# A change to a kernel

A Trainium2 kernel in raw Bass. Each change is traced through the code before it is run; then its result is given, and at the end why.

## The inputs

From the reference program:

~~~python
D_MODEL = 1024
BATCH = 1
SEQ = 256
DEPTH = 2
HEAD_DIM = 64
HEADS_PER_GROUP = 8
DILATION_GROUPS = ((128, 1), (512, 4), (2048, 16))
N_GROUPS = len(DILATION_GROUPS)
ATTN_WIDTH = N_GROUPS * HEADS_PER_GROUP * HEAD_DIM
ATTN_OUT_WIDTH = HEADS_PER_GROUP * HEAD_DIM
CONV_CH = D_MODEL
CONV_WIDTH = 31
D_FF = ((8 * D_MODEL // 3 + 255) // 256) * 256
IN_WIDTH = 3 * ATTN_WIDTH + 2 * CONV_CH + 2 * D_MODEL
ROPE_THETA = 10000.0
Q_BLOCK = 128
EPS = 1e-6
NEG = -1e30
RNN_WIDTH = 1024
RNN_BLOCKS = 16
RNN_CONV = 4
LRU_C = 8.0
NSA_HEADS = 16
NSA_KV_HEADS = 4
GQA_REP = NSA_HEADS // NSA_KV_HEADS
CMP_BLOCK = 32
CMP_STRIDE = 16
CMP_HIDDEN = 128
SLC_BLOCK = 64
SLC_TOPK = 4
WINDOW = 256
Q_CHUNK = 64
FORCE_BONUS = 1.0e4
ROPE_THETA_2 = 500000.0
ROPE_DIM = HEAD_DIM // 4
SC_WIDTH = D_MODEL
SC_CONV = 3
D_FF_2 = 2816
FFN_CONV = 3
NEG_2 = -1e30
AB_SPLITS = (RNN_WIDTH, RNN_WIDTH, NSA_HEADS * HEAD_DIM) + (NSA_KV_HEADS * HEAD_DIM,) * 6 + (3 * NSA_HEADS,)
def setup_inputs(seed=0):
    out = dict(first_inputs(seed))
    for name, value in second_inputs(seed + 1).items():
        if name != "x":
            out[name + "_2"] = value
    return out
def setup_inputs(seed=0):
    import zlib
    import numpy as np
    out = dict(_drawn_inputs(seed))
    spreads = {}
    factors = {'ffn1_norm': 2.679,
     'mix_norm': 3.199,
     'q_norm': 8.0,
     'k_norm': 8.0,
     'conv_ln_g': 2.694,
     'ffn2_norm': 3.201,
     'norm_ffn_post_2': 3.105,
     'lru_b_r_2': 8.0,
     'lru_b_i_2': 8.0,
     'cmp_pe_k_2': 45.493,
     'cmp_pe_v_2': 8.0,
     'sc_conv_b_2': 6.031,
     'ffn_conv_b_2': 3.492}
    for name, (base, spread) in spreads.items():
        noise = np.random.default_rng([zlib.crc32(name.encode()), seed]).standard_normal(out[name].shape)
        drawn = base * np.exp(spread * noise) if base else spread * noise
        out[name] = __import__('jax').numpy.asarray(drawn.astype(out[name].dtype))
    for name, factor in factors.items():
        out[name] = (out[name] * factor).astype(out[name].dtype)
    return out
~~~

## The kernel

This version passes the check below. Parts that the changes do not touch are left out, as marked.

~~~python
import math
from contextlib import ExitStack
import numpy as np
import concourse.bass as bass
from concourse import mybir
ALU = mybir.AluOpType
ACT = mybir.ActivationFunctionType
F32 = mybir.dt.float32
F32R = mybir.dt.float32r
X_AXIS = mybir.AxisListType.X
P = 128
D_MODEL = 1024
SEQ = 256
DEPTH = 2
KT = D_MODEL // P
TT = SEQ // P
D_FF = 2816
FT = D_FF // P
# ... lines 19 to 22 left out
QT = GROUPS * GT
# ... lines 24 to 36 left out
HALF_BLOCK = CMP_STRIDE // 2
# ... lines 38 to 49 left out
class Count:
    def __init__(self):
        self.count, self.now, self.per, self.before = {}, None, {}, {}
    def next(self, sem, k=1):
        self.count[sem.name] = n = self.count.get(sem.name, 0) + k
        return n if self.now is None else self.now * self.per[sem.name] + n
    def last(self, sem):
        return self.count[sem.name]
    def skip(self, sem, k):
        self.count[sem.name] = self.count.get(sem.name, 0) + k
    def turn(self, i, per):
        self.now, self.per = i, {sem.name: k for sem, k in per}
        self.before = {name: self.count.get(name, 0) for name in self.per}
# ... lines 63 to 68 left out
def vector_columns():
    at, n = {}, 0
    for l in range(DEPTH):
        for name, width in (("ffn1_norm", KT), ("mix_norm", KT), ("ffn2_norm", KT), ("final_norm", KT),
# ... lines 73 to 76 left out
                            ("ffn_post", KT), ("ffn_conv_w", FT * SHORT_TAPS), ("ffn_conv_b", FT)):
# ... lines 78 to 87 left out
for _name, _width in (("mean_all", P), ("one", 1), ("eps", 1), ("eps_sq", 1),
# ... lines 89 to 99 left out
def shape_tables():
# ... lines 101 to 103 left out
    t["mean_all"] = np.full((P, P), 1.0 / D_MODEL)
# ... lines 105 to 125 left out
    half = HD // 8
# ... lines 127 to 147 left out
    t["eps"] = np.full((P, 1), EPS)
    t["eps_sq"] = np.full((P, 1), EPS * EPS)
    return np.concatenate([t[n] for n in TABLES], 1).astype(np.float32)
def build(nc, x_in, weights, vecs_in, tables_in, bv_in, mod_in, out):
    with ExitStack() as ctx:
        def sb(name, *shape, dt=F32):
            return ctx.enter_context(nc.sbuf_tensor(name, [P, *shape], dt))
        def sem(name):
            return ctx.enter_context(nc.semaphore(name))
        x = sb("x", KT, SEQ)
        work = sb("work", KT, SEQ)
        work_row = work[:, :, :].rearrange("p k t -> p (k t)")
# ... lines 160 to 183 left out
        tiny = sb("tiny", 8, KT)
# ... lines 185 to 254 left out
        def half(b, k):
            return bank[b][:, k * SEQ:(k + 1) * SEQ]
        def two(ap):
            return ap.rearrange("p (a b) -> p a b", a=2)
        def tab(name):
            at, width = TABLES[name]
            return tabs[:, at:at + width]
        def vec(name, l, k=0, width=1):
            at = VEC[name, l] + k
            return vecs[:, at:at + width]
        def rows(ap, n):
            return ap[:, None, :].broadcast_to([P, n, ap.shape[-1]])
        def cols(ap, n):
            return ap[:, :, None].broadcast_to([P, ap.shape[1], n])
        def compression_operand(kind):
            name = ("pe_k", "pe_v")[kind]
            for t in range(2):
                at = t * (HALF_BLOCK + P)
                pe = vec(name, 0, t * HALF_BLOCK, HALF_BLOCK)
                yield lambda h, at=at: h[:, :, at:at + HALF_BLOCK], rows(pe, NSA_KV)
            yield lambda h: h[:, :, HALF_BLOCK:HALF_BLOCK + P], kcs[:, kind, :, 0:SEQ:2]
        norm_tab_loaded = sem("norm_tables_loaded")
        x_loaded = sem("x_and_first_norm_factors_loaded")
        vecs_loaded = sem("vectors_loaded")
        tabs_loaded = sem("other_tables_loaded")
        w_full = [sem(f"weight_tile_full{i}") for i in range(RAW)]
        hi_ready = sem("weight_high_parts_ready")
        lo_ready = [sem(f"weight_low_part_ready{i}") for i in range(SPLIT)]
        w_used = sem("weight_tiles_used")
        pair_full = sem("pair_in_psum")
        pair_free = [sem(f"pair_bank_free{i}") for i in range(2)]
        dve_link = sem("dve_result_written")
# ... lines 287 to 292 stand in the diff
        h_ready = sem("normed_tile_ready")
        x_ready = sem("x_tiles_updated")
        y_pair = sem("mixer_output_pair_taken")
        y_down = sem("ffn_output_bank_taken")
        gate_ready = sem("activated_gate_ready")
        gate_copied = sem("gate_tile_copied")
        gate_convolved = sem("gate_tile_convolved")
        hid_ready = sem("hidden_tile_ready")
        down_full = sem("down_bank_full")
        v_bias_full = sem("v_bias_loaded")
        high_ready = sem("high_part_ready")
        h_high = sem("normed_tile_high_part_ready")
        hm_full = sem("head_mean_in_psum")
        hm_root = sem("head_root_ready")
# ... lines 307 to 376 left out
        cpt_ready = sem("compressed_probabilities_turned_ready")
        co_full = sem("compressed_output_in_psum")
        co_free = sem("compressed_output_taken")
        y2_ready = sem("nsa_rows_ready")
        yfm_full = sem("nsa_turned_in_psum")
        yfm_ready = sem("nsa_turned_ready")
        bgv_ready = sem("short_conv_gated")
        out_ready = sem("output_ready")
        out_done = sem("output_stored")
        block = ctx.enter_context(nc.Block())
        N_TILES = weights.shape[0]
        units = TT * GH
        nsa_units = TT * NSA_HEADS
        @block.sync
        def _(sp):
            w = Count()
            sp.dma_start(tabs[:, 0:NORM_TAB], tables_in[:, 0:NORM_TAB]).then_inc(norm_tab_loaded, 16)
            sp.dma_start(x[:, :, :], x_in).then_inc(x_loaded, 16)
            sp.dma_start(vecs[:, 0:KT], vecs_in[:, 0:KT]).then_inc(x_loaded, 16)
            for n in range(RAW):
                sp.dma_start(w_raw[:, n, :], weights[n]).then_inc(w_full[n], 16)
                if n == SPLIT - 1:
                    sp.dma_start(vecs[:, KT:], vecs_in[:, KT:]).then_inc(vecs_loaded, 16)
                    sp.dma_start(tabs[:, NORM_TAB:], tables_in[:, NORM_TAB:]).then_inc(tabs_loaded, 16)
            whole = N_TILES // RAW
            with sp.Fori(1, whole) as i:
                for n in range(RAW):
                    sp.wait_ge(lo_ready[n % SPLIT], i * (RAW // SPLIT) + (n // SPLIT + 1 - RAW // SPLIT))
                    tile = weights[bass.ds(i * RAW + n, 1)].rearrange("a p w -> (a p) w")
                    sp.dma_start(w_raw[:, n, :], tile).then_inc(w_full[n], 16)
            for n in range(whole * RAW, N_TILES):
                sp.wait_ge(lo_ready[n % SPLIT], (n - RAW) // SPLIT + 1)
                sp.dma_start(w_raw[:, n % RAW, :], weights[n]).then_inc(w_full[n % RAW], 16)
            for k in range(0, KT, 2):
                sp.wait_ge(out_ready, w.next(out_ready))
                sp.dma_start(out[:, k:k + 2, :], x[:, k:k + 2, :]).then_inc(out_done, 16)
            sp.wait_ge(out_done, w.next(out_done, 16 * KT // 2))
# ... lines 414 to 434 left out
        def _(pe):
# ... lines 436 to 439 left out
            def mm(o, lhs, rhs, start=True, stop=True, sig=None, share=False):
                ins = pe.matmul(o, lhs, rhs, start=start, stop=stop, skip_group_check=share)
                if sig is not None:
                    ins.then_inc(sig, 1)
                elif state["release"]:
                    ins.then_inc(w_used, 1)
                    state["release"] = False
                return ins
# ... lines 448 to 455 left out
            def product(o, n, k, hi, lo, first, last, sig=None, share=False):
                at = slice(k * P, k * P + P)
                mm(o, w_hi[:, n, at], hi, first, False, share=share)
                mm(o, w_hi[:, n, at], lo, False, False, share=share)
                mm(o, w_lo[:, n, at], hi, False, last, sig, share)
            def pair_bank(frees="pair"):
                k = state["pair"] % 2
                if owed[k] is not None:
# ... lines 464 to 474 left out
            def column(o, each=None, sig=None, order=range(KT), hi=normed_hi, lo=normed_lo):
                n = slot()
                for k, kt in enumerate(order):
                    if each is not None:
# ... lines 479 to 482 left out
            def normed_pair(b):
                tiles = [slot(), slot()]
                for kt in range(KT):
                    pe.wait_ge(h_high, w.next(h_high))
                    at = slice(kt * P, kt * P + P)
                    for c, n in enumerate(tiles):
                        mm(half(b, c), w_hi[:, n, at], h_hi[:, kt, :], (c, kt) == (0, 0), False, share=True)
                        mm(half(b, c), w_lo[:, n, at], h_hi[:, kt, :], False, False, share=True)
                for c, n in enumerate(tiles):
                    for kt in range(KT):
                        if c == 0:
                            pe.wait_ge(h_ready, w.next(h_ready))
                        mm(half(b, c), w_hi[:, n, kt * P:kt * P + P], h_lo[:, kt, :], False, kt == KT - 1,
                           pair_full if c and kt == KT - 1 else None, share=True)
                    slot_done()
            def late_pair(b, each, early, hi, lo):
                tiles = [slot(), slot()]
                for kt in range(early):
                    pe.wait_ge(each, w.next(each))
                    for c, n in enumerate(tiles):
                        product(half(b, c), n, kt, hi(kt), lo(kt), (c, kt) == (0, 0), False, share=True)
                for c, n in enumerate(tiles):
                    for kt in range(early, KT):
                        if c == 0:
                            pe.wait_ge(each, w.next(each))
                        product(half(b, c), n, kt, hi(kt), lo(kt), False, kt == KT - 1,
                                pair_full if c and kt == KT - 1 else None, share=True)
                    slot_done()
            def column_pair(each=None, frees="pair", order=range(KT), between=None, hi=normed_hi, lo=normed_lo):
                b = pair_bank(frees)
                if each is h_ready:
                    normed_pair(b)
                    return
                column(half(b, 0), each, order=order, hi=hi, lo=lo)
                if between is not None:
                    between()
                column(half(b, 1), sig=pair_full, order=order, hi=hi, lo=lo)
            def keep_busy(count, o=half(0, 0)):
# ... lines 521 to 530 stand in the diff
                    pe.wait_ge(pair_mean_ready, w.next(pair_mean_ready))
                for kt in range(KT):
                    pe.wait_ge(sq_ready, w.next(sq_ready))
                    mm(half(6, 0), pair_mean[:, l, kt:kt + 1].broadcast_to([P, P]), work[:, kt, :], kt == 0, kt == KT - 1,
                       stat_full if kt == KT - 1 else None)
                for kt in range(KT):
                    mm(half(3, 0), tab("mean_all"), work[:, kt, :], kt == 0, kt == KT - 1, square_used)
            def ffn(mod=False, first=None):
                def down(j, par, last=False):
                    n = slot()
                    pe.wait_ge(hid_ready, w.next(hid_ready))
                    for m in range(KT):
                        product(half(m // 2, m % 2), n, m, hid_hi[:, par, :], hid_lo[:, par, :],
                                j == 0 and m % 2 == 0, last, down_full if last and m % 2 else None, share=True)
                    slot_done()
                column_pair(h_ready, None)
                if first is not None:
                    first()
                column_pair(None, None)
                down(0, 0)
                t0, p0 = state["tile"], state["pair"]
# ... lines 552 to 561 left out
                state["tile"], state["pair"] = t0 + 3 * (FT - 2), p0 + FT - 2
                down(FT - 1, (FT - 1) % 2, last=True)
            def token_product(o, tok, kt, n, at, first, last, sig=None):
                mm(o, h_hi[:, kt, tok], w_hi[:, n, at], first, False, share=True)
                mm(o, h_lo[:, kt, tok], w_hi[:, n, at], False, False, share=True)
                mm(o, h_hi[:, kt, tok], w_lo[:, n, at], False, last, sig, share=True)
# ... lines 568 to 587 left out
            def turn(o, src, sig=None):
                ins = pe.transpose(o, src, tab("identity"))
                if sig is not None:
                    ins.then_inc(sig, 1)
            def first_mixer(l):
# ... lines 593 to 596 left out
                def qk_stats(i):
# ... lines 598 to 600 left out
                    for c in range(2):
                        for qt in range(TT):
                            at = 4 * TT * (i % 2) + (c * TT + qt) * 2
                            mm(bank[2][:, at:at + 2], sq_buf[:, i % 2, c * SEQ + qt * P:c * SEQ + (qt + 1) * P],
                               tab("mean_head")[:, 0:P:HD], sig=hm_full if (c, qt) == (1, TT - 1) else None)
                def spread_roots(i):
# ... lines 607 to 609 left out
                    for c in range(2):
                        for qt in range(TT):
                            for par in range(2):
                                at = (c * TT + qt) * 2 + par
                                mm(bank[6][par * HD:(par + 1) * HD, (c * TT + qt) * P:(c * TT + qt + 1) * P],
                                   head_roots[:, i % 2, at:at + 1].broadcast_to([P, HD]), tab("identity"),
# ... lines 616 to 628 left out
                def scores(u):
# ... lines 630 to 633 left out
                    for g in range(GROUPS):
                        k0, k1 = (0, SEQ) if g == 0 else (qt * P, (qt + 1) * P)
                        at = 0 if g == 0 else SEQ + (g - 1) * P
                        mm(bank[u % 2][:, at:at + k1 - k0],
# ... lines 638 to 644 left out
                def values(u):
                    hd, qt = u // TT, u % TT
                    pe.wait_ge(pt_ready, w.next(pt_ready))
                    for b, (tt, g) in enumerate(((0, 0), (1, 0), (qt, 1), (qt, 2))):
                        mm(bank[6 + qt][:, hd * HD:(hd + 1) * HD], probs_t[:, u % 2, b * P:(b + 1) * P],
# ... lines 650 to 665 left out
                for kt in range(KT):
                    mm(half(0, 0), tab("mean_all"), conv[:, kt, :], kt == 0, kt == KT - 1,
# ... lines 668 to 674 left out
                for kt in range(KT):
                    if kt % (KT // 2) == 0:
                        pe.wait_ge(csq_ready, w.next(csq_ready))
                    mm(half(1, 0), tab("mean_all"), work[:, kt, :], kt == 0, kt == KT - 1,
# ... lines 679 to 695 left out
            def mod_cols():
# ... lines 697 to 700 left out
                for m in range(KT):
                    mm(bank[7][:, m:m + 1], mod_sum[:, part % 2, m * P:(m + 1) * P], tab("one"),
                       sig=mod_col_full if m == KT - 1 else None)
                state["release"] = release
            def recurrent_nsa_mixer():
# ... lines 706 to 710 left out
                for kind in range(2):
                    for g in range(NSA_KV):
                        mm(half(2 * kind + g // 2, g % 2), tab(f"dup{g % 2}"),
# ... lines 714 to 717 left out
                def q_rotated(i):
                    if i >= 2:
                        pe.wait_ge(qrot_free, w.next(qrot_free))
                    mm(bank[6 + i % 2][:, :], tab("rot16"), qn[:, 2 * i:2 * i + 2, :].rearrange("p a b -> p (a b)"),
                       sig=qrot_full)
                def k_rotated(kind):
                    for g in range(NSA_KV):
                        src = zk[:, kind, (g // 2) * SEQ:(g // 2 + 1) * SEQ]
                        mm(half(g // 2, g % 2), tab(f"dup{g % 2}"), src)
                        mm(half(2 + g // 2, g % 2), tab(f"rotdup{g % 2}"), src,
# ... lines 728 to 757 left out
                for kind in range(2):
                    pe.wait_ge(kcs_split, w.next(kcs_split))
                    for t in range(2):
                        n = slot()
                        at = kind * SEQ + t * NSA_KV
                        for k in range(KT):
                            first = t * 2 * HALF_BLOCK + k
                            pairs = slice(first, first + HALF_BLOCK * N_CMP + 1, HALF_BLOCK)
# ... lines 766 to 773 left out
                mm(bank[6][:, 0:NSA_KV * N_CMP], vec("wk2", 0, 0, P), hk)
                pe.wait_ge(hrep_ready, w.next(hrep_ready))
                for g in range(NSA_KV):
                    mm(bank[6][:, HD + g * HD:HD + (g + 1) * HD], hrep[:, g].rearrange("p a b -> p (a b)"),
# ... lines 778 to 783 left out
                for qt in range(TT):
                    for par in range(2):
                        for k in range(NSA_HEADS // 2):
                            hd = 2 * k + par
                            g, p0 = hd // NSA_REP, HD * par
                            mm(bank[par][:, k * CMP_ROOM:k * CMP_ROOM + N_CMP], q_half(qn, hd, qt),
# ... lines 790 to 800 left out
                    for g in range(NSA_KV):
                        mm(half(6 + g // 2, g % 2), pct[:, g * P:(g + 1) * P],
                           v4[:, g].rearrange("p a b -> p (a b)"), sig=co_full if g == NSA_KV - 1 else None)
                pe.wait_ge(co_free, w.next(co_free))
                def scores(u):
# ... lines 806 to 809 left out
                    for br in range(2):
                        mm(bank[u % 2][:, br * length:(br + 1) * length], q_half(qr, hd, qt),
# ... lines 812 to 818 left out
                def values(u):
# ... lines 820 to 825 left out
                    for br in range(2):
                        for kt in range(qt + 1):
                            at = (r * 2 + br) * HD
                            mm(bank[6 + lot % 2][:, at:at + HD],
# ... lines 830 to 888 left out
        def _(act):
# ... lines 890 to 894 left out
            def lam_exponential():
                act.wait_ge(lam_ready, w.next(lam_ready))
                act_f(tiny[:, 1, :], tiny[:, 0, :], ACT.Exp, scale=-1.0).then_inc(lam_exp, 1)
# ... lines 898 to 902 left out
                        act.wait_ge(w_used, w.next(w_used))
                    act_f(w_hi[:, n % SPLIT, :], w_raw[:, n % RAW, :], ACT.Copy).then_inc(hi_ready, 1)
                    state["split"] += 1
            def next_pair(tiles=2, wait=True):
                state["tile"] += tiles
                high_parts(state["tile"] + 1)
                if wait:
                    act.wait_ge(pair_full, w.next(pair_full))
                else:
                    w.skip(pair_full, 1)
                b = UP + state["pair"] % 2
                state["pair"] += 1
                return b, pair_free[b - UP]
            def squares(src, ready, tiles=None):
                for kt in range(KT):
                    if kt % 2 == 0 and ready is not None:
                        act.wait_ge(ready, w.next(ready))
                    act_f(work[:, kt, :], src[:, kt, :], ACT.Square).then_inc(sq_ready, 1)
                if tiles is not None:
                    high_parts(tiles)
                act.wait_ge(stat_full, w.next(stat_full))
                act_f(rinv[:, :], half(6, 0), ACT.Sqrt, bias=tab("eps")).then_inc(root_ready, 1)
                high_parts(state["tile"] + 2)
            def norm(ready, shift, tiles=None):
                squares(x, ready, tiles)
                for kt in range(KT):
                    act.wait_ge(scaled, w.next(scaled))
                    act_f(h_hi[:, kt, :], work[:, kt, :], ACT.Identity,
                          bias=shift[:, kt:kt + 1] if shift is not None else 0.0).then_inc(h_high, 1)
                w.skip(h_ready, KT)
            def norm_pair(shift, o):
                for kt in range(KT):
                    if kt % 2 == 0:
                        act.wait_ge(x_ready, w.next(x_ready))
                    act_f(work[:, kt, :], x[:, kt, :], ACT.Square).then_inc(sq_ready, 1)
                act.wait_ge(stat_full, w.next(stat_full))
                act_f(rinv[:, :], half(6, 0), ACT.Sqrt, bias=tab("eps_sq")).then_inc(root_ready, 1)
                high_parts(state["tile"] + 2)
                for kt in range(KT):
                    act.wait_ge(scaled, w.next(scaled))
                    act_f(h_hi[:, kt, :], work[:, kt, :], ACT.Identity,
                          bias=shift[:, kt:kt + 1] if shift is not None else 0.0).then_inc(h_high, 1)
                w.skip(h_ready, KT)
                act.wait_ge(h_ready, w.last(h_ready))
                act.wait_ge(square_used, w.next(square_used, KT))
                act_f(o, half(3, 0), ACT.Sqrt, bias=tab("eps")).then_inc(root_ready, 1)
# ... lines 949 to 952 left out
            def ffn_steps(step):
                t0 = state["tile"]
                high_parts(t0 + 2)
                with act.Fori(0, FT // 2 - 1) as i:
                    w.turn(i, [(pair_full, 2), (gate_convolved, 2 * (step is conv_step)), (w_used, 6)]
                           + [(s, 16) for s in w_full])
                    for j in range(2):
                        step(j, t0 + 3 * j)
                        high_parts(t0 + 3 * j + 5)
                w.turned(FT // 2 - 1)
                state["split"] += 3 * (FT - 4)
                for j in range(FT - 2, FT):
                    step(j % 2, t0 + 3 * j)
                    high_parts(min(t0 + 3 * j + 5, t0 + 3 * FT + 1))
                state["tile"], state["pair"] = t0 + 3 * FT, state["pair"] + FT
# ... lines 968 to 986 left out
            def first_mixer(l):
                norm(x_ready, None)
# ... lines 989 to 995 left out
                def head_root(i):
                    act.wait_ge(hm_full, w.next(hm_full))
                    act_f(head_roots[:, i % 2, :], bank[2][:, 4 * TT * (i % 2):4 * TT * (i % 2 + 1)], ACT.Sqrt,
                          bias=tab("eps")).then_inc(hm_root, 1)
# ... lines 1000 to 1014 left out
                w.skip(qk_ready, 2)
# ... lines 1016 to 1040 left out
                def conv_silu(kt):
                    act.wait_ge(cnorm, w.next(cnorm))
                    act_f(work[:, kt, :].rearrange("p (h a l) -> p h a l", h=2, l=2),
# ... lines 1044 to 1050 left out
                for k in range(0, KT, KT // 2):
                    act.wait_ge(centred, w.next(centred))
                    act_f(work[:, k:k + KT // 2, :], conv[:, k:k + KT // 2, :], ACT.Square).then_inc(csq_ready, 1)
# ... lines 1054 to 1060 left out
                act_f(rinv[:, :], half(1, 0), ACT.Sqrt, bias=tab("eps")).then_inc(croot, 1)
                gate_pair(UNIT_GATES // 2 + 1)
                high_parts(state["tile"] + 2)
                for i in range(KT // 2):
# ... lines 1065 to 1067 left out
                    for kt in (2 * i, 2 * i + 1):
                        act.wait_ge(csilu, w.next(csilu))
                        act_f(h_hi[:, kt, :], work[:, kt, :], ACT.Copy).then_inc(high_ready, 1)
# ... lines 1071 to 1082 left out
            def recurrent_nsa_mixer():
# ... lines 1084 to 1087 left out
                for k in range(0, KT, 4):
                    ins = act_f(x[:, k:k + 4, :], work[:, k:k + 4, :], ACT.Copy)
# ... lines 1090 to 1097 left out
                for kind in range(2):
                    if kind:
# ... lines 1100 to 1102 left out
                        act_f(hb[:, 0:1], tab("one"), ACT.Sigmoid)
# ... lines 1104 to 1124 left out
                for m in range(KT):
                    ins = act_f(a_exp[:, m, :], th[:, m, :], ACT.Exp, scale=tiny[:, 0, m:m + 1])
# ... lines 1127 to 1136 left out
                act_f(amp, th, ACT.Sqrt, scale=-1.0).then_inc(amp_ready, 1)
# ... lines 1138 to 1152 left out
                for kind in range(2):
                    ins = act_f(tiny[:, 6, kind:kind + 1], bank[3][:, kind * SEQ:kind * SEQ + 1], ACT.Copy)
                ins.then_inc(act_link, 1)
                act.wait_ge(act_link, w.next(act_link))
                for kind in range(2):
                    at = kind * SEQ + (N_CMP + 1) * NSA_KV
                    ins = act_f(hb[:, kind:kind + 1], bank[3][:, at:at + 1], ACT.Identity,
                                bias=tiny[:, 6, kind:kind + 1])
# ... lines 1161 to 1198 left out
                    act.wait_ge(yfm_full, w.next(yfm_full))
                    act_f(h_hi[:, 4 * (b % 2):4 * (b % 2) + 4, (b // 2) * P:(b // 2 + 1) * P],
                          bank[b][:, :].rearrange("p (k t) -> p k t", k=4), ACT.Copy).then_inc(high_ready, 1)
                for i in range(KT // 2):
                    next_pair(wait=False)
                state["pair"] += 1
            def short_conv_mixer():
                for m in range(KT):
                    b, _ = next_pair()
                    act_f(gate_a[:, m % 2, :], half(b, 0), ACT.Copy).then_inc(gate_copied, 1)
                for i in range(KT // 2):
                    next_pair(wait=i == KT // 2 - 1)
                split_high(vconv, vc_sum)
                for i in range(KT // 2):
                    next_pair(wait=False)
            act.wait_ge(norm_tab_loaded, w.next(norm_tab_loaded, 16))
            act.wait_ge(x_loaded, w.next(x_loaded, 32))
            for l in range(DEPTH):
                if l == 0:
                    norm(None, None, 0)
                    act.wait_ge(vecs_loaded, w.next(vecs_loaded, 16))
                    first_vectors()
                ffn_steps(plain_step)
                first_mixer(l)
                norm(res_pair, None)
                ffn_steps(plain_step)
                if l == DEPTH - 1:
                    act.wait_ge(mod_ready, w.next(mod_ready, MOD_PARTS))
                norm_pair(*((modv[:, 0, 0, :], gate_a[:, 0, :]) if l == DEPTH - 1 else (None, work[:, 0, :])))
            for l in range(DEPTH):
                if l:
                    act.wait_ge(mod_ready, w.next(mod_ready, MOD_PARTS))
                    norm(x_ready, modv[:, l, 0, :])
                recurrent_nsa_mixer() if l == 0 else short_conv_mixer()
                squares(y, y_pair)
                norm(x_ready, modv[:, l, 3, :])
# ... lines 1235 to 1237 left out
        def _(dve):
# ... lines 1239 to 1241 left out
            def first_vectors():
# ... lines 1243 to 1251 left out
                v.scalar_tensor_tensor(tiny[:, 0, :], lam, -1.0, lam, ALU.mult, ALU.max).then_inc(lam_ready, 1)
            def lam_vectors():
                lam = vec("lam", 0, 0, KT)
                v.tensor_scalar(tiny[:, 5, :], lam, -1.0, 0.0, ALU.mult, ALU.max).then_inc(dve_link, 1)
                dve.wait_ge(dve_link, w.next(dve_link))
                dve.wait_ge(lam_exp, w.next(lam_exp))
                e, s, q, r = tiny[:, 1, :], tiny[:, 2, :], tiny[:, 3, :], tiny[:, 4, :]
# ... lines 1259 to 1273 left out
                v.scalar_tensor_tensor(r, r, 2.0, tiny[:, 5, :], ALU.mult, ALU.add).then_inc(dve_link, 1)
                dve.wait_ge(dve_link, w.next(dve_link))
                v.tensor_scalar(tiny[:, 0, :], r, -8.0, None, ALU.mult)
# ... lines 1277 to 1279 left out
            def low_parts(upto):
                while state["split"] <= min(upto, N_TILES - 1):
                    n = state["split"]
                    dve.wait_ge(hi_ready, w.next(hi_ready))
                    v.tensor_tensor(w_lo[:, n % SPLIT, :], w_raw[:, n % RAW, :],
                                    w_hi[:, n % SPLIT, :].bitcast(F32), ALU.subtract
                                    ).then_inc(lo_ready[n % SPLIT], 1)
                    state["split"] += 1
            def advance(tiles=2):
                state["tile"] += tiles
                low_parts(state["tile"] + 1)
            def next_pair(tiles=2, wait=True):
                advance(tiles)
                if wait:
                    dve.wait_ge(pair_full, w.next(pair_full))
                else:
                    w.skip(pair_full, 1)
                b = UP + state["pair"] % 2
                state["pair"] += 1
                return b, pair_free[b - UP]
            def skip_pairs(n, tiles=2):
                for _ in range(n):
                    next_pair(tiles, False)
            def h_low(kt, shift):
# ... lines 1304 to 1310 stand in the diff
                v.reciprocal(rinv[:, :], rinv[:, :]).then_inc(dve_link, 1)
                dve.wait_ge(dve_link, w.next(dve_link))
                if first:
                    low_parts(1)
                for kt in range(KT):
                    v.scalar_tensor_tensor(work[:, kt, :], x[:, kt, :], gain[:, kt:kt + 1], rinv[:, :],
                                           ALU.mult, ALU.mult).then_inc(scaled, 1)
                for kt in range(KT):
# ... lines 1319 to 1324 stand in the diff
                dve.wait_ge(dve_link, w.next(dve_link))
                for kt in range(KT):
                    dve.wait_ge(square_used, w.next(square_used))
                    if l == 0:
                        v.scalar_tensor_tensor(work[:, kt, :], x[:, kt, :], gain[:, kt:kt + 1], rinv[:, :],
                                               ALU.mult, ALU.mult).then_inc(scaled, 1)
                    else:
                        in_order(kt, gain, rinv[:, :], scaled)
                for kt in range(KT):
                    h_low(kt, 0.0 if shift is None else shift[:, kt:kt + 1])
                low_parts(state["tile"] + 2)
            def in_order(kt, gain, root, done):
                o = work[:, kt, :].rearrange("p (a h l) -> p h a l", h=2, l=2)
                for r in range(2):
                    at = slice(r * P, (r + 1) * P)
                    ins = v.scalar_tensor_tensor(o[:, r], x[:, kt, at].rearrange("p (a l) -> p a l", l=2), gain[:, kt:kt + 1],
                                                 root[:, at].rearrange("p (a l) -> p a l", l=2), ALU.mult, ALU.mult)
                ins.then_inc(done, 1)
            def new_root(root):
                dve.wait_ge(root_ready, w.next(root_ready))
                v.reciprocal(root, root).then_inc(dve_link, 1)
                dve.wait_ge(dve_link, w.next(dve_link))
            def renew(tiles):
                gain, root = vec("final_norm", 0, 0, KT), work[:, 0, :]
                for kt in tiles:
                    v.scalar_tensor_tensor(x[:, kt, :], x[:, kt, :], gain[:, kt:kt + 1], root, ALU.mult, ALU.mult)
            def split_low(raw, done):
                for kt in range(KT):
                    if kt % 2 == 0:
                        dve.wait_ge(high_ready, w.next(high_ready))
# ... lines 1355 to 1360 stand in the diff
                for kt in range(0, KT + 2, 2):
                    if kt < KT:
                        for k in (kt, kt + 1):
                            ins = v.scalar_tensor_tensor(work[:, k, :], y[:, k, :], gain[:, k:k + 1], rinv[:, :],
                                                         ALU.mult, ALU.mult)
                        ins.then_inc(dve_link, 1)
                    if kt:
                        dve.wait_ge(dve_link, w.next(dve_link))
                        v.tensor_tensor(x[:, kt - 2:kt, :], x[:, kt - 2:kt, :], work[:, kt - 2:kt, :], ALU.add
                                        ).then_inc(done, 1)
                low_parts(state["tile"] + 2)
            def hidden(par):
                g, b = gate_a[:, par, :], UP + par
                dve.wait_ge(gate_ready, w.next(gate_ready))
# ... lines 1375 to 1393 left out
            def ffn_steps(l=None, fresh=False):
                assert state["pair"] % 2 == 0
                t0 = state["tile"]
                links = 2 * SHORT_TAPS
                at = None if l is None else (VEC["ffn_conv_w", l], VEC["ffn_conv_b", l])
                low_parts(t0 + 2)
                if at:
                    with dve.Fori(0, FT // 2 - 1) as i:
                        w.turn(i, [(gate_ready, 2), (dve_link, links), (hi_ready, 6), (gate_copied, 2)])
                        for j in range(2):
                            gate_conv(j, i * 2 + j, *at)
                            low_parts(t0 + 3 * j + 3)
                            hidden(j)
                            low_parts(t0 + 3 * j + 5)
                    w.turned(FT // 2 - 1)
                    state["split"] += 3 * (FT - 4)
                    for j in range(FT - 2, FT):
                        gate_conv(j % 2, j, *at)
                        low_parts(t0 + 3 * j + 3)
                        hidden(j % 2)
                        low_parts(min(t0 + 3 * j + 5, t0 + 3 * FT))
                else:
                    for j in range(FT):
# ... lines 1417 to 1419 left out
                        low_parts(t0 + 3 * j + 3)
                        if j < FT - 1:
                            mod_tiles(2 if j < 3 else 1)
                        low_parts(min(t0 + 3 * j + 5, t0 + 3 * FT))
                        if fresh and j == 3:
                            new_root(work[:, 0, :])
                        if fresh and j in (4, 5):
                            renew(range((j - 4) * KT // 2, (j - 3) * KT // 2))
                        if j - 2 in (2 * MOD_TURNS[0], 2 * sum(MOD_TURNS[:2])):
                            mod_vector()
                state["tile"] = t0 + 3 * FT
                w.skip(pair_full, FT)
                state["pair"] += FT
                for b in range(4):
                    dve.wait_ge(down_full, w.next(down_full))
                    if l is None:
                        v.scalar_tensor_tensor(x[:, 2 * b:2 * b + 2, :], two(bank[b][:, :]), 0.5,
# ... lines 1437 to 1443 stand in the diff
                    dve.wait_ge(dve_link, w.next(dve_link))
                    for k in range(taps):
                        for m in (m0, m0 + 1):
                            if state["conv"] % (2 * taps) >= 2:
                                dve.wait_ge(conv_link, w.next(conv_link))
                            state["conv"] += 1
                            tap = weight(m, k)
                            if k == 0:
                                ins = v.tensor_scalar(dst[:, m, :], src[:, m, k:k + SEQ], tap, bias(m),
                                                      ALU.mult, ALU.add)
                            else:
                                ins = v.scalar_tensor_tensor(dst[:, m, :], src[:, m, k:k + SEQ], tap, dst[:, m, :],
                                                             ALU.mult, ALU.add)
                            ins.then_inc(conv_link, 1)
                            yield ins
                    dve.wait_ge(conv_link, w.next(conv_link, 2))
            def first_mixer(l):
                if l == 0:
                    dve.wait_ge(tabs_loaded, w.next(tabs_loaded, 16))
                norm(vec("mix_norm", l, 0, KT))
# ... lines 1464 to 1470 left out
                for m in range(KT):
# ... lines 1472 to 1482 left out
                    low_parts(state["tile"] + 2)
# ... lines 1484 to 1487 left out
                def q_or_k(i):
# ... lines 1489 to 1494 left out
                    low_parts(state["tile"] + 2)
                    dve.wait_ge(halves_full[i % 2], w.next(halves_full[i % 2], 64))
                    v.scalar_tensor_tensor(two(t2), two(z_swapped[:, i % 2, :]), vec(gain + "_gain_swapped", l, g),
                                           rows(tab("sin"), 2), ALU.mult, ALU.mult).then_inc(rot_free, 1)
                    v.scalar_tensor_tensor(two(z), two(z), vec(gain + "_gain", l, g), rows(tab("cos"), 2),
# ... lines 1500 to 1502 left out
                def scale_heads(i):
                    dst, t0 = (qf if i < QT // 2 else kf), 2 * i % QT
                    dve.wait_ge(dve_link, w.next(dve_link))
                    dve.wait_ge(spread_full, w.next(spread_full))
                    v.tensor_tensor(dst[:, t0:t0 + 2, :], two(bank[6][:, :]), two(z_buf[:, i % 2, :]), ALU.mult
                                    ).then_inc(qk_ready, 1)
                w.skip(pair_full, QT)
# ... lines 1510 to 1516 left out
                for i in range(QT // 2):
# ... lines 1518 to 1521 left out
                    low_parts(state["tile"] + 2)
# ... lines 1523 to 1525 left out
                for u in range(units):
                    dve.wait_ge(sc_full, w.next(sc_full))
                    qt = u % TT
                    v.tensor_tensor_reduce(scores_s[:, u % 2, :], bank[u % 2][:, :], tab(f"mask{qt}"), -SCALE, -4.0 * NEG,
# ... lines 1530 to 1533 left out
                w.skip(pair_full, UNIT_GATES // 2)
                state["pair"] += UNIT_GATES // 2
                some_taps(KT * CONV_TAPS)
                v.memset(tiny[:, 7, :], 0.0).then_inc(conv_ready, 1)
                low_parts(state["tile"] + 2)
# ... lines 1539 to 1567 left out
                low_parts(state["tile"] + 2)
                dve.wait_ge(gates_ready, w.next(gates_ready))
                for i in range(KT // 2):
                    b, free = next_pair(1, wait=False)
                    for kt in (2 * i, 2 * i + 1):
                        dve.wait_ge(high_ready, w.next(high_ready))
                        v.tensor_tensor(h_lo[:, kt, :], work[:, kt, :], h_hi[:, kt, :].bitcast(F32), ALU.subtract
# ... lines 1575 to 1585 left out
                for i in range(KT // 2):
# ... lines 1587 to 1594 left out
                    v.memset(tiny[:, 7, :], 0.0).then_inc(dve_link, 1)
# ... lines 1596 to 1632 left out
            def recurrent_nsa_mixer():
# ... lines 1634 to 1659 left out
                def rotate_q(i):
                    dve.wait_ge(qrot_full, w.next(qrot_full))
                    t = two(rtmp[:, i % 2, :])
                    v.tensor_tensor(t, two(bank[6 + i % 2][:, :]), rows(tab("sin16"), 2), ALU.mult).then_inc(qrot_free, 1)
                    v.tensor_tensor(qr[:, 2 * i:2 * i + 2, :], qn[:, 2 * i:2 * i + 2, :], rows(tab("cos16"), 2),
# ... lines 1665 to 1674 left out
                v.memset(tiny[:, 7, :], 0.0).then_inc(xc_sum, 1)
# ... lines 1676 to 1685 left out
                def rotate_k(kind):
                    dve.wait_ge(kr_full, w.next(kr_full))
                    for b in range(2):
                        t = two(rtmp[:, b, :])
                        o = kr[:, kind, 2 * b:2 * b + 2, :]
                        v.tensor_tensor(t, two(bank[2 + b][:, :]), rows(tab("sin16"), 2), ALU.mult)
                        v.tensor_tensor(o, two(bank[b][:, :]), rows(tab("cos16"), 2), ALU.mult).then_inc(dve_link, 1)
# ... lines 1693 to 1710 left out
                low_parts(state["tile"] + 2)
# ... lines 1712 to 1719 left out
                low_parts(state["tile"] + 2)
# ... lines 1721 to 1723 left out
                low_parts(state["tile"])
# ... lines 1725 to 1728 left out
                low_parts(state["tile"] + 1)
# ... lines 1730 to 1734 left out
                low_parts(state["tile"] + 1)
# ... lines 1736 to 1749 left out
                for g in range(NSA_KV):
                    src = bank[6][:, HD + g * HD:HD + (g + 1) * HD]
                    ins = v.tensor_tensor(v4[:, g], rows(src, NSA_REP), cols(tab("own_rep"), HD), ALU.mult)
                ins.then_inc(cmp_ready, 1)
                for qt in range(TT):
                    dve.wait_ge(cs_full, w.next(cs_full))
                    by_parity = scc.rearrange("p (h par) n -> p par h n", par=2)
                    for par in range(2):
                        src = bank[par][:, 0:NSA_HEADS // 2 * CMP_ROOM].rearrange(
                            "p (h n) -> p h n", n=CMP_ROOM)[:, :, 0:N_CMP]
                        ins = v.scalar_tensor_tensor(by_parity[:, par], src, SCALE,
                                                     rows(tab(f"cmp{qt}"), NSA_HEADS // 2), ALU.mult, ALU.add)
# ... lines 1762 to 1775 left out
                    v.scalar_tensor_tensor(rc, rc, tab(f"seen{qt}"), gate, ALU.mult, ALU.mult).then_inc(dve_link, 1)
# ... lines 1777 to 1806 left out
                for u in range(nsa_units):
# ... lines 1808 to 1811 left out
                    for br in range(2):
                        v.tensor_tensor_reduce(s[:, br], bank[u % 2][:, br * length:(br + 1) * length],
                                               tab(f"causal{qt}"), -SCALE, -4.0 * NEG, ALU.add, ALU.min,
# ... lines 1815 to 1831 left out
                w.skip(pair_full, KT // 2)
                state["pair"] += KT // 2
                add_branches(lots - 1)
                v.memset(tiny[:, 7, :], 0.0).then_inc(y2_ready, 1)
# ... lines 1836 to 1846 left out
            def short_conv_mixer():
                v.memset(vpad[:, :, 0:SHORT_TAPS - 1], 0.0)
                for m in range(KT):
                    b, free = next_pair(wait=False)
                    dve.wait_ge(gate_copied, w.next(gate_copied))
                    v.tensor_tensor(vpad[:, m, SHORT_TAPS - 1:SHORT_TAPS - 1 + SEQ], gate_a[:, m % 2, :], half(b, 1),
                                    ALU.mult).then_inc(free, 1)
                steps = depthwise(SHORT_TAPS, vpad, vconv, lambda m, k: vec("sc_conv_w", 0, m * SHORT_TAPS + k),
                                  lambda m: vec("sc_conv_b", 0, m))
                next(steps)
                for i in range(KT // 2):
                    b, _ = next_pair()
                    for _ in range(2 * SHORT_TAPS):
                        next(steps, None)
                    v.tensor_tensor(vconv[:, 2 * i:2 * i + 2, :], vconv[:, 2 * i:2 * i + 2, :], two(bank[b][:, :]),
                                    ALU.mult).then_inc(vc_sum, 1)
                split_low(vconv, bgv_ready)
                for i in range(KT // 2):
                    b, _ = next_pair()
                    v.tensor_copy(y[:, 2 * i:2 * i + 2, :], two(bank[b][:, :])).then_inc(y_pair, 1)
            dve.wait_ge(x_loaded, w.next(x_loaded, 32))
            for l in range(DEPTH):
                if l == 0:
                    low_parts(2)
                    norm(vec("ffn1_norm", l, 0, KT), first=True)
                    dve.wait_ge(vecs_loaded, w.next(vecs_loaded, 16))
                    first_vectors()
                ffn_steps(fresh=l > 0)
                first_mixer(l)
                if l == 0:
                    lam_vectors()
                norm(vec("ffn2_norm", l, 0, KT))
                ffn_steps()
                if l == DEPTH - 1:
                    dve.wait_ge(mod_ready, w.next(mod_ready, MOD_PARTS))
                    v.tensor_tensor(pair_gain[:, l, :], vec("final_norm", l, 0, KT), modv[:, 0, 1, :], ALU.mult
                                    ).then_inc(dve_link, 1)
                    dve.wait_ge(dve_link, w.next(dve_link))
                norm_pair(l, modv[:, 0, 0, :] if l == DEPTH - 1 else None)
            for l in range(DEPTH):
                if l:
                    dve.wait_ge(mod_ready, w.next(mod_ready, MOD_PARTS))
                    norm(modv[:, l, 1, :], modv[:, l, 0, :])
# ... lines 1890 to 1894 left out
                norm(modv[:, l, 4, :], modv[:, l, 3, :])
# ... lines 1896 to 1903 left out
def weight_tiles(a):
# ... lines 1905 to 1907 left out
    def ffn(gate, up, down):
        g, u = block_tiles(gate), block_tiles(up)
        d = down.reshape(FT, P, TILE)
        add(g[0]), add(u[0])
        for j in range(1, FT):
            add(g[j]), add(u[j]), add(d[j - 1])
        add(d[FT - 1])
# ... lines 1915 to 2031 left out
~~~

## The check

Each version is built for the chip and then run in the instruction-level simulator with its race detector on. The run must end, and the outputs must be finite and agree with the reference within bounds. A version can fail by a data race, a semaphore race, a deadlock, NaN or inf, wrong values, a read of memory that it has not written, or a refusal by the build. The simulator fills memory that was never written with NaN and refuses most reads of bytes that still belong to an earlier tile. The race detector takes semaphore waits and drains, with what follows from them, as order. Queue order serves between TensorE's matmuls and transposes, except in the row-tile case below; on another engine it does not order a compute instruction's write after an earlier compute instruction's read, whatever the distance. It also counts as data races, when nothing orders them, two engines on one PSUM bank and 32-partition quadrant, reads included; two matmuls from different row tiles of one tiling mode into one bank and quadrant; and two Pool instructions in which different Q7 cores both read or both write the same 16 partitions, the cores being counted from each operand's start partition. A wait on an engine's compute instruction covers its earlier compute instructions. Most reads of SBUF or PSUM bytes last written under another tensor's name are refused, padding included.

## Change 1, to the kernel above

~~~diff
--- before.py
+++ after.py
@@ -287,6 +287,7 @@
         act_link = sem("act_result_written")
         pool_link = sem("pool_result_written")
         sq_ready = sem("squares_ready")
+        sq_sum = sem("squares_added_in_pairs")
         stat_full = sem("mean_square_in_psum")
         root_ready = sem("root_ready")
         scaled = sem("tile_scaled_by_rinv")
@@ -521,10 +522,11 @@
                 for _ in range(count):
                     mm(o[:, 0:P], tab("mean_all"), tab("mean_all"))
             def mean_squares(then=0):
-                for kt in range(KT):
-                    pe.wait_ge(sq_ready, w.next(sq_ready))
-                    mm(half(6, 0), tab("mean_all"), work[:, kt, :], kt == 0, kt == KT - 1,
-                       stat_full if kt == KT - 1 else None)
+                w.skip(sq_ready, KT)
+                for kt in (0, 1, 4, 5):
+                    if kt % 4 == 0:
+                        pe.wait_ge(sq_sum, w.next(sq_sum))
+                    mm(half(6, 0), tab("mean_all"), work[:, kt, :], kt == 0, kt == 5, stat_full if kt == 5 else None)
                 keep_busy(then)
             def mean_pair(l):
                 if l == 0:
@@ -1304,7 +1306,15 @@
                 dve.wait_ge(h_high, w.next(h_high))
                 v.scalar_tensor_tensor(h_lo[:, kt, :], work[:, kt, :], shift, h_hi[:, kt, :].bitcast(F32),
                                        ALU.add, ALU.subtract).then_inc(h_ready, 1)
+            def add_squares():
+                for k in range(0, KT, 4):
+                    dve.wait_ge(sq_ready, w.next(sq_ready, 4))
+                    v.tensor_tensor(work[:, k:k + 2, :], work[:, k:k + 2, :], work[:, k + 2:k + 4, :], ALU.add
+                                    ).then_inc(sq_sum, 1)
+                if state["tile"]:
+                    low_parts(state["tile"] + 1)
             def norm(gain, shift=None, first=False):
+                add_squares()
                 if first:
                     low_parts(0)
                 dve.wait_ge(root_ready, w.next(root_ready))
@@ -1319,6 +1329,8 @@
                     h_low(kt, 0.0 if shift is None else shift[:, kt:kt + 1])
                 low_parts(state["tile"] + 2)
             def norm_pair(l, shift):
+                w.skip(sq_ready, KT)
+                low_parts(state["tile"] + 1)
                 gain = pair_gain[:, l, :]
                 dve.wait_ge(root_ready, w.next(root_ready))
                 v.reciprocal(rinv[:, :], rinv[:, :]).then_inc(dve_link, 1)
@@ -1355,6 +1367,7 @@
                     v.tensor_tensor(h_lo[:, kt, :], raw[:, kt, :], h_hi[:, kt, :].bitcast(F32), ALU.subtract
                                     ).then_inc(done, 1)
             def add_normed(gain, done):
+                add_squares()
                 dve.wait_ge(root_ready, w.next(root_ready))
                 v.reciprocal(rinv[:, :], rinv[:, :]).then_inc(dve_link, 1)
                 dve.wait_ge(dve_link, w.next(dve_link))
@@ -1437,7 +1450,6 @@
                                                x[:, 2 * b:2 * b + 2, :], ALU.mult, ALU.add).then_inc(x_ready, 1)
                     else:
                         v.tensor_copy(y[:, 2 * b:2 * b + 2, :], two(bank[b][:, :])).then_inc(y_down, 1)
-                low_parts(t0 + 3 * FT + 1)
             def depthwise(taps, src, dst, weight, bias):
                 for m0 in range(0, KT, 2):
                     v.memset(tiny[:, 7, :], 0.0).then_inc(dve_link, 1)
~~~

### Trace

1. The hunks in order.
 - Hunk 1 declares semaphore `sq_sum`.
 - Hunk 2 changes PE `mean_squares`: it skips the count of `sq_ready` by 8, waits on `sq_sum` before tiles 0 and 4, and sums `work` tiles 0, 1, 4, 5 into `half(6, 0)` (bank 6). `stat_full` rises on tile 5.
 - Hunk 3 adds DVE `add_squares`: two in-place adds in `work`, each after four more `sq_ready`, each raising `sq_sum`; then `low_parts(state["tile"] + 1)` if `state["tile"]` is nonzero. `norm` now starts with it.
 - Hunk 4: `norm_pair` skips `sq_ready` by KT and calls `low_parts(state["tile"] + 1)`.
 - Hunk 5: `add_normed` starts with `add_squares()`.
 - Hunk 6 removes `low_parts(t0 + 3 * FT + 1)` from the end of DVE `ffn_steps`.

2. Arithmetic. KT = 8. At k=0 DVE does tiles 0,1 += tiles 2,3; at k=4, tiles 4,5 += tiles 6,7. PE sums 0, 1, 4, 5, with start on kt=0 and stop on kt=5. All eight squares enter once, and `mean_all` is 1/1024. The value is the same mean apart from rounding order.

3. Counts of `sq_ready`. ACT raises it eight times per `squares` and eight per `norm_pair`. DVE takes 4+4 in `add_squares` and skips 8 in `norm_pair`. PE skips 8 in `mean_squares`, while `mean_pair` still waits eight times one by one. All are absolute counts, so each printed use advances 8 on each engine and they agree. `sq_sum` goes 1, 2 on the first use and 3, 4 on the second; PE waits for the same values.

4. Is the new in-place add legal? Both inputs are fp32 SBUF slices of `work` starting at partition 0, so they share a start quadrant. The output covers exactly the first input's bytes. `tensor_tensor` has no 2-port mode on the Vector engine, as the Trainium skill states on its VectorE page, so no second port runs ahead over the overlap. The operands are legal.

5. Could the scaled writes into `work` race with the reads? DVE writes `work[:, kt, :]` only after `root_ready`. ACT raises that after `stat_full`, which comes from the last PE read; PE itself waited on `sq_sum`, raised by the adds. Therefore both the PE reads and the DVE reads of tiles 2, 3, 6, 7 precede the scaling through semaphores. The add itself reads squares after `sq_ready` 4 and 8, and ACT's tiles come in order 0 to 7.

6. New dependency to examine: `stat_full` formerly needed only ACT squares and PE. It now also needs DVE to reach `add_squares`. So anything on DVE in front of `add_squares` that waits for ACT work placed after `act.wait_ge(stat_full, ...)` closes a cycle. The first call is checked for this in full.

7. First call, ACT side. After `norm_tab_loaded` and `x_loaded`, ACT runs `norm(None, None, 0)`, which runs `squares(x, None, 0)`. It writes eight squares (`sq_ready` reaches 8), then `if tiles is not None: high_parts(tiles)`, that is `high_parts(0)`. Then comes `act.wait_ge(stat_full, w.next(stat_full))`, value 1. Only after that, past the Sqrt, comes `high_parts(state["tile"] + 2)`.
 `high_parts` runs on `state["split"]`; its loop head is left out, but its printed body does one tile per trip, raising `hi_ready` once and adding 1 to `split`. Its argument is used elsewhere as the last tile index, as `low_parts` prints in full. So `high_parts(0)` gives tile 0, and `hi_ready` stands at 1 when ACT stops at `stat_full`.

8. First call, DVE side. After `x_loaded` the code is `low_parts(2)` and then `norm(vec("ffn1_norm", l, 0, KT), first=True)`. `low_parts(2)` runs `while state["split"] <= min(2, N_TILES - 1)`:
 - n=0: waits `hi_ready` 1, satisfied by ACT's tile 0; writes `w_lo[:, 0]`.
 - n=1: waits `hi_ready` 2. ACT has raised 1 only.
 - n=2 would wait for 3.
 DVE is thus stopped at n=1, before `norm` and before `add_squares`.

9. First call, PE side. `mean_squares` reaches kt=0 and runs `pe.wait_ge(sq_sum, w.next(sq_sum))`, value 1. `sq_sum` is raised only in `add_squares` on DVE. No matmul of the mean starts, so `stat_full` stays 0.

10. Does the ring close? ACT waits on `stat_full` from PE; PE waits on `sq_sum` from DVE; DVE waits on `hi_ready` 2 from ACT, whose next `hi_ready` lies behind the `stat_full` wait. Before the change PE needed only `sq_ready`, so `stat_full` came, ACT ran `high_parts(0 + 2)`, and `low_parts(2)` finished. The change breaks that escape.

11. Might something open it? The initial `state` of ACT and DVE is left out. DVE must start at split 0, because the sync queue's reloads wait on `lo_ready` counts of one per tile in order, and PE uses the low part of every tile. An earlier start on ACT would need `hi_ready` raised before `norm`, yet the main lines of ACT show only two waits before it. The guard `if state["tile"]` inside `add_squares` skips low parts for the first call only within the function; the explicit `low_parts(2)` in front of it remains. Nor do the `low_parts(0)` and `low_parts(1)` inside `norm` matter, since they come later. The ring stands.

12. Remaining places, briefly. After an FFN, DVE now calls `add_squares` before the low parts of t0+3·FT+1. ACT finished `high_parts` up to that index at the end of its `ffn_steps`, before the squares, so those waits can be met. The removed call carried `hi_ready` waits and `lo_ready` increments only; `add_squares` or `norm_pair` issues the same tiles with `state["tile"]` = t0+3·FT. The `low_parts` at the end of `add_squares` follows both `sq_sum` increments, so it does not withhold the mean.
 What stands before `add_normed` in lines 1890 to 1894 is left out.

13. Weighing. The sums, counts, operands and memory order hold. The first normalisation, however, blocks on every schedule: DVE sits in `low_parts(2)` for tile 1, ACT at `stat_full`, PE at `sq_sum`. No value is wrong before that point, since nothing gets past it. The forecast is a deadlock at the very start of the kernel.

Verdict before the run: it deadlocks (chance of passing: 4 in 100).

### Result

The version deadlocked.

~~~text
DeadlockException: Deadlock detected!
simulate(): machine quiescent with 64 timeline(s) still parked — deadlock:
  core 0 I-12605: parked on SemWait { wait: SyncWait { sync_type: semaphore, id: 123, ant_name: Some("mean_square_in_psum"), wait_mode: sem_ge_imm, wait_value: Some(1), wait_reg: None }, receive_overhead_ns: 8 }
  core 0 I-142: parked on SemWait { wait: SyncWait { sync_type: semaphore, id: 190, ant_name: Some("mod_weight_used"), wait_mode: sem_ge_imm, wait_value: Some(1), wait_reg: None }, receive_overhead_ns: 8 }
  core 0 I-15078: parked on SemWait { wait: SyncWait { sync_type: semaphore, id: 110, ant_name: Some("weight_high_parts_ready"), wait_mode: sem_ge_imm, wait_value: Some(2), wait_reg: None }, receive_overhead_ns: 7 }
[cut]
~~~

## Trying a fix

Steps 8 to 10 found it: `weight_high_parts_ready` 2 is `low_parts(2)` at tile 1, and `mean_square_in_psum` 1 is ACT behind the withheld `sq_sum`. The message is cut after three waits. The adds must come before any low part beyond tile 0; `norm` already issues parts 0, 1 and 2 itself.

~~~diff
--- before.py
+++ after.py
@@ -1880,5 +1880,4 @@
             for l in range(DEPTH):
                 if l == 0:
-                    low_parts(2)
                     norm(vec("ffn1_norm", l, 0, KT), first=True)
                     dve.wait_ge(vecs_loaded, w.next(vecs_loaded, 16))
~~~

DVE now reaches `add_squares` with only `x_loaded` before it. Then `low_parts(0)` needs `hi_ready` 1, raised before ACT's `stat_full` wait; `low_parts(1)` and the closing `low_parts(2)` follow `root_ready`, after which ACT runs `high_parts(2)`. Each tile keeps one wait and one increment. Parts 0 and 1 precede the `h_low` results that PE uses. The remaining risk is a second cycle or race in a left-out mixer line, hidden by this early stop; a pass is more likely. Chance of passing: 85 in 100.

The patched version passed the check.

The pass confirms that moving the low parts behind `add_squares` opens the ring; the patched version was not run on a chip. It cures the fault and keeps the paired adds. It gives up having the low parts of tiles 1 and 2 ahead of DVE's wait for the first root. "The adds must come before any low part beyond tile 0" holds only with `high_parts(0)`: by the printed calls, passing 2 to ACT's first `norm` would also open this ring, though that version was not run. That `state["tile"]` starts at 0 rests on left-out lines.

## Why change 1 failed

The deciding rule is in the code: a wait whose only increment lies behind another wait of the same ring can never be met. Before the change PE's mean waited on `sq_ready` alone, so `stat_full` came without DVE and the early `low_parts(2)` was harmless. A chip would hang too: the Trainium skill, under debugging hangs, lists unsatisfiable semaphore waits as a cause of hangs. Not run on a chip.

The trace in hindsight. The forecast before the run of the change was right, and steps 7 to 10 decided it. Step 7 rested on the left-out loop head of `high_parts`, and step 11 on the left-out initial `state`; the parked waits and the pass of the patched version agree with both. What step 12 left unseen in front of `add_normed` stays unseen in print, but the patched version leaves those lines alone and passed, so no second deadlock was hidden there.

To carry over. When a reduction step moves onto another engine, list everything that engine does before it, and check that none of those waits needs an increment that its producer issues only after the reduction's result.
